# A change to a kernel

A Trainium2 kernel in Tile. Each change is traced through the code before it is run; then its result is given, and at the end why.

## The inputs

From the reference program:

~~~python
D_MODEL = 1024
BATCH = 1
SEQ = 1024
DEPTH = 2
HEAD_DIM = 64
NSA_HEADS = 8
NSA_KV_HEADS = 2
CMP_LEN = 32
CMP_STRIDE = 16
SEL_LEN = 64
SEL_TOPK = 16
NSA_WINDOW = 512
SWA_HEADS = 8
SWA_KV_HEADS = 2
SWA_WINDOW = 128
Q_BLOCK = 128
MLSTM_HEADS = 4
MLSTM_QK_DIM = 128
MLSTM_V_DIM = 256
MLSTM_CHUNK = 64
CONV_WIDTH = 4
FFN_HIDDEN = -(-8 * D_MODEL // (3 * 256)) * 256
RMS_EPS = 1e-6
NEG_INF = -1e30
FORCE_SCORE = 1e9
NSA_REP = NSA_HEADS // NSA_KV_HEADS
SWA_REP = SWA_HEADS // SWA_KV_HEADS
AB_SPLITS = (NSA_HEADS * HEAD_DIM,) + (NSA_KV_HEADS * HEAD_DIM,) * 6 + (NSA_HEADS * 3, SWA_HEADS * HEAD_DIM, SWA_KV_HEADS * HEAD_DIM, SWA_KV_HEADS * HEAD_DIM)
AB_IN = sum(AB_SPLITS)
AB_MIX = (NSA_HEADS + SWA_HEADS) * HEAD_DIM
C_SPLITS = (2 * MLSTM_HEADS * MLSTM_QK_DIM, MLSTM_HEADS * MLSTM_V_DIM, MLSTM_HEADS * MLSTM_V_DIM, MLSTM_HEADS, MLSTM_HEADS)
C_IN = sum(C_SPLITS)
C_MIX = MLSTM_HEADS * MLSTM_V_DIM
kernel_name = 'nsa_swasink_mlstm_hybrid'
~~~

The reference program's inputs, by name, type and shape:

~~~text
x: float32 [1, 1024, 1024]
norm_mix: float32 [2, 1024]
norm_ffn: float32 [2, 1024]
ffn_w_gate: float32 [2, 1024, 2816]
ffn_w_up: float32 [2, 1024, 2816]
ffn_w_down: float32 [2, 2816, 1024]
ab_w_in: float32 [1, 1024, 2072]
ab_gate_bias: float32 [1, 24]
nsa_pos_k: float32 [1, 32, 64]
nsa_pos_v: float32 [1, 32, 64]
nsa_cmp_k_w1: float32 [1, 2048, 64]
nsa_cmp_k_w2: float32 [1, 64, 64]
nsa_cmp_v_w1: float32 [1, 2048, 64]
nsa_cmp_v_w2: float32 [1, 64, 64]
swa_sinks: float32 [1, 8]
ab_w_out: float32 [1, 1024, 1024]
c_w_in: float32 [1, 1024, 3080]
c_conv_w: float32 [1, 4, 1024]
c_conv_b: float32 [1, 1024]
c_igate_bias: float32 [1, 4]
c_fgate_bias: float32 [1, 4]
c_w_out: float32 [1, 1024, 1024]
final_norm: float32 [1024]
~~~

## The kernel

This version passes the check below. Parts that the changes do not touch are left out, as marked.

~~~python
import numpy as np
import concourse.bass as bass
import concourse.tile as tile
from concourse import mybir
from concourse.masks import make_identity
from itertools import chain
F32 = mybir.dt.float32
F32R = mybir.dt.float32r
AF = mybir.ActivationFunctionType
OP = mybir.AluOpType
AX = mybir.AxisListType
PSUM = bass.MemoryType.PSUM
D, T, P, H5 = 1024, 1024, 128, 512
NC = D // P
FFN = 2816
NEG = -1e30
EPS = 1e-6
ORDER = (3, 2, 1, 0)
PAGES = {"h": 16, "k": 20, "w": 12, "f": 16, "q": 8}
PAGE = 520
EB = 12
OX = ((0, 0), (0, 0), (0, 1), (0, 1))
class Net:
    def __init__(self, tc, a, out):
        self.tc, self.nc, self.a, self.out = tc, tc.nc, a, out
        self.attn = False
        self.hq = [None, None]
        self.xq = {}
    def page(self, tag, name, dt=F32, w=H5):
        return self.pg.tile([P, PAGE], dt, name=name, tag=tag, bufs=PAGES[tag])[:, :w]
    def pair(self, tag, name):
        return self.page(tag, name, F32R), self.page(tag, name, F32R)
    def resid(self, hf, c):
        if c % 4 == 0:
            self.hq[hf] = self.pg.tile([P, 4, PAGE], F32, name="r", tag="r", bufs=4)
        return self.hq[hf][:, c % 4, :H5]
    def acc(self, name="acc"):
        if self.attn == "sinks":
            return self.ps.tile([P, H5], F32, name=name, tag="pb", bufs=3)
        if self.attn:
            return self.ps.tile([P, H5], F32, name=name, tag="pa", bufs=2)
        return self.ps.tile([P, H5], F32, name=name, tag="acc", bufs=3)
    def tmp_ps(self, name="tp"):
        if self.attn:
            return self.ps.tile([P, H5], F32, name=name, tag="T", bufs=2)
        return self.ps.tile([P, H5], F32, name=name, tag="tp", bufs=3)
    def setup(self, ctx):
        tc, nc = self.tc, self.nc
        self.cst = ctx.enter_context(tc.tile_pool(name="cst", bufs=1))
        self.wp = ctx.enter_context(tc.tile_pool(name="wp", bufs=2))
        self.pg = ctx.enter_context(tc.tile_pool(name="pg", bufs=1))
        self.sm = ctx.enter_context(tc.tile_pool(name="sm", bufs=4))
        self.ps = ctx.enter_context(tc.tile_pool(name="ps", bufs=4, space=PSUM))
        self.dr = ctx.enter_context(tc.tile_pool(name="dr", bufs=1, space=bass.MemoryType.DRAM))
    def consts(self):
        nc, a = self.nc, self.a
        c = self.cst.tile([P, 5 * PAGE], F32, name="consts")
# ... lines 58 to 64 left out
        rows = self.wp.tile([80, P], F32, name="vrows", tag="vrows", bufs=1)
# ... lines 66 to 75 left out
    def flat(ap):
        n = 1
        for s in ap.shape:
            n *= s
        return bass.AP(tensor=ap.tensor, offset=ap.offset, ap=[[1, n]])
    def v(self, name, i):
        c = self.col[name] + i
        return self.vec[:, c:c + 1]
    def hi_copy(self, out, in_, eng="pool"):
        nc = self.nc
        if eng == "pool":
            nc.gpsimd.tensor_scalar(out, in_, 1.0, 0.0, op0=OP.mult, op1=OP.add)
        elif eng == "act":
            nc.scalar.copy(out, in_)
        else:
            nc.vector.tensor_copy(out, in_)
    def lo_sub(self, out, in_, hi):
        self.nc.vector.tensor_tensor(out, in_, hi.bitcast(F32), op=OP.subtract)
    def parts(self, x, tag, eng, to=None):
        hi, lo = to or self.pair(tag, "hi")
        self.hi_copy(hi, x, eng)
        self.lo_sub(lo, x, hi)
        return hi, lo
    def load_raw(self, src, kc=8):
        st = self.raw_w()
        st = st.rearrange("p k n -> p (k n)").rearrange("p (k n) -> p k n", k=kc)
        self.last_raw = self.nc.sync.dma_start(st, src.rearrange("(k p) n -> p k n", p=P))
        return st
    def load_w(self, src, kc, width=256):
        nc = self.nc
        st = self.raw_w()
        self.last_w = nc.sync.dma_start(st[:, :kc, :width], src.rearrange("(k p) n -> p k n", p=P))
        return [st[:, :kc, i:min(i + P, width)] for i in range(0, width, P)]
    def raw_w(self):
        t = self.wp.tile([P, 4 * PAGE], F32, name="ws", tag="ws")
        return t[:, :2048].rearrange("p (k n) -> p k n", k=8)
    def both_w(self):
        t = self.wp.tile([P, 4 * PAGE], F32R, name="whl", tag="whl")
        return t[:, :2048].rearrange("p (i k n) -> p i k n", i=2, k=8)
    def small_w(self):
        t = self.wp.tile([P, 2 * PAGE], F32R, name="wh", tag="wh", bufs=4)
        return t[:, :1024].rearrange("p (i k n) -> p i k n", i=2, k=4)
# ... lines 118 to 130 left out
    def product(self, ps, w, xs, start=True, stop=True):
        nc = self.nc
        n = len(xs)
        for k, (xh, xl) in enumerate(xs):
            nc.tensor.matmul(ps, w[:, 0, k], xh, start=(start and k == 0), stop=False)
            nc.tensor.matmul(ps, w[:, 0, k], xl, start=False, stop=False)
            nc.tensor.matmul(ps, w[:, 1, k], xh, start=False, stop=(stop and k == n - 1))
    def product_steps(self, ps, w, xs):
        for k in range(0, len(xs), 2):
            for i in (k, k + 1):
                xh, xl = xs[i]
                self.nc.tensor.matmul(ps, w[:, 0, i], xh, start=i == 0, stop=False)
                self.nc.tensor.matmul(ps, w[:, 0, i], xl, start=False, stop=False)
                self.nc.tensor.matmul(ps, w[:, 1, i], xh, start=False, stop=i == len(xs) - 1)
            if k + 2 < len(xs):
                yield
    def load_narrow(self, cols, width):
        nc = self.nc
        st = self.raw_w()
        nc.vector.memset(st[:, :, :width], 0.0)
        for src, c in cols:
            nc.sync.dma_start(st[:, :, c:c + src.shape[1]], src.rearrange("(k p) n -> p k n", p=P))
        w = self.both_w()
        hi = w[:, 0, :, 0:width]
        self.hi_copy(hi, st[:, :, :width], "act")
        self.lo_sub(w[:, 0, :, width:2 * width], st[:, :, :width], hi)
        return w[:, 0, :, 0:2 * width]
    def narrow(self, w, hf, out, n, page):
        nc = self.nc
        width = w.shape[2] // 2
        ps = self.tmp_ps()
        for k, (xh, xl) in enumerate(self.xs[hf]):
            nc.tensor.matmul(ps[:2 * width], w[:, k], xh, start=k == 0, stop=False)
            nc.tensor.matmul(ps[:2 * width], w[:, k], xl, start=False, stop=k == NC - 1)
        rb = self.rb(hf)
        nc.vector.tensor_tensor(page, ps[width:width + n], rb[width:width + n], op=OP.mult)
        nc.vector.tensor_tensor(out, ps[:n], rb[:n], op=OP.mult)
        nc.vector.tensor_add(out, out, page)
    def norm_begin(self):
        self.xs = [[None] * NC for _ in range(2)]
        self.sq = [None, None]
    def rsqrt(self, out, ss):
        nc = self.nc
        nc.vector.tensor_scalar(ss, ss, 1.0 / D, EPS, op0=OP.mult, op1=OP.add)
        nc.scalar.activation(out, ss, AF.Ln)
        nc.scalar.activation(out, out, AF.Exp, scale=-0.5)
        nc.vector.tensor_mul(ss, ss, out)
        nc.vector.scalar_tensor_tensor(ss, ss, -0.5, out, op0=OP.mult, op1=OP.mult)
        nc.vector.scalar_tensor_tensor(out, ss, 1.5, out, op0=OP.add, op1=OP.mult)
    def norm_chunk(self, h, hf, c, gname, gi):
        self.norm_parts(h, hf, c, gname, gi)
        self.square(h, hf)
    def norm_parts(self, h, hf, c, gname, gi):
        nc = self.nc
        g = self.v(gname, gi * NC + c)
        xh, xl = self.xpair(hf)
        self.last_parts = nc.gpsimd.tensor_scalar(xh, h, g, 0.0, op0=OP.mult, op1=OP.add)
        nc.vector.scalar_tensor_tensor(xl, h, g, xh.bitcast(F32), op0=OP.mult, op1=OP.subtract)
        self.xs[hf][c] = (xh, xl)
    def square(self, h, hf):
        nc = self.nc
        if self.sq[hf] is None:
            self.sq[hf] = self.rms[hf]
            nc.scalar.activation(self.sq[hf], h, AF.Square)
        else:
            t = self.page("w", "sqt")
            nc.scalar.activation(t, h, AF.Square)
            nc.vector.tensor_add(self.sq[hf], self.sq[hf], t)
    def norm_end(self):
        self.rbs = [None, None]
    def rb(self, hf):
        if self.rbs[hf] is None:
            nc = self.nc
            p = self.acc("nrm") if self.attn else self.ps.tile([P, H5], F32, name="nrm", tag="ts", bufs=3)
# ... lines 205 to 215 left out
    def times_r(self, out, ps, hf, scale=1.0):
        nc = self.nc
        if scale == 1.0:
            nc.vector.tensor_tensor(out, ps, self.rb(hf), op=OP.mult)
        else:
            nc.vector.scalar_tensor_tensor(out, ps, scale, self.rb(hf), op0=OP.mult, op1=OP.mult)
# ... lines 222 to 225 left out
        def load(hf, i):
            for j in range(4):
                t = self.xt[hf, i, j] = self.page("k", "xt", w=H5)
                nc.sync.dma_start(t, x[hf * H5 + j * P:hf * H5 + (j + 1) * P, i * H5:(i + 1) * H5])
# ... lines 230 to 239 left out
    def begin(self):
        nc, xt = self.nc, self.xt
        self.hs = self.dr.tile([22, P, T], F32, name="hs")
        self.spill = self.dr.tile([NC, P, T], F32, name="spill")
        self.sd = self.dr.tile([11, P, 4, H5], F32, name="sd")
        self.xs = [[None] * NC for _ in range(2)]
        self.rbs = []
        for hf in range(2):
            ss = self.sm.tile([P, 4, 2], F32, name="ss", bufs=1)
# ... lines 249 to 259 left out
            r = self.sm.tile([P, 2, 4], F32, name="r1", bufs=1)
# ... lines 261 to 268 left out
            nc.scalar.copy(rb, p)
            self.rbs.append(rb)
    def attn_consts(self):
        nc, a = self.nc, self.a
        misc = self.misc = self.at.tile([P, 4 * PAGE], F32, name="misc")
        self.misc2 = self.small[:, 0:131]
        self.kvc = self.at.tile([P, 2 * PAGE], F32R, name="kvc")[:, :3 * P]
# ... lines 276 to 291 left out
    def xpair(self, key):
        t = self.xq.pop(key, None)
        if t is None:
            t = self.xq[key] = self.pg.tile([P, 4, PAGE], F32R, name="x", tag="oh" if key == "oh" else "x",
                                              bufs=4 if key == "oh" else 8)
            return t[:, 0, :H5], t[:, 1, :H5]
        return t[:, 2, :H5], t[:, 3, :H5]
    def oxpair(self, hf, i):
        if i == 0:
            self.oq[hf] = self.pg.tile([P, 4, PAGE], F32R, name="ox", tag="ox", bufs=6)
        return self.oq[hf][:, 2 * i, :H5], self.oq[hf][:, 2 * i + 1, :H5]
    def four(self):
        t = self.pg.tile([P, 4, PAGE], F32, name="m", tag="m", bufs=4)
        return [t[:, i, :H5] for i in range(4)]
    def kv_page(self, br, g, i):
        if (br, g) not in self.kv:
            self.kv[br, g] = self.pg.tile([P, 4, PAGE], F32R, name="kv", tag="kv", bufs=6)
        return self.kv[br, g][:, i, :H5]
    def build_k(self, kf, br, hf):
        nc = self.nc
        for g in range(2):
            k = self.kv_page(br, g, hf)
            s, o = slice(64 * g, 64 * g + 64), slice(64 - 64 * g, 128 - 64 * g)
            self.hi_copy(k[s], kf[s], "act")
            self.lo_sub(k[o], kf[s], k[s])
            self.K[br, g, hf] = k
    def build_v(self, vf, br, hf):
        nc = self.nc
        p = self.tmp_ps()
        for j in range(4):
            nc.tensor.transpose(p[:, j * P:(j + 1) * P], vf[:, j * P:(j + 1) * P], self.ident)
        pv = p.rearrange("p (j g d) -> p j g d", j=4, g=2)
        for g in range(2):
            vt = self.kv_page(br, g, 2 + hf)
            vv = vt.rearrange("p (j h d) -> p j h d", j=4, h=2)
            nc.scalar.copy(vv[:, :, 0], pv[:, :, g])
            nc.vector.tensor_tensor(vv[:, :, 1], pv[:, :, g], vv[:, :, 0].bitcast(F32), op=OP.subtract)
            self.V[br, g, hf] = vt
    def ab_in(self):
# ... lines 331 to 333 left out
        self.qs = self.dr.tile([2, 2, H5, T], F32, name="qs")
        self.kvs = {}
        QA, KC, VC, KS, VS, KW, VW, G, QB, KB, VB = (0, 512, 640, 768, 896, 1024, 1152, 1280, 1304, 1816, 1944)
        def q_tile(kind, mt):
            def f(ps, hf):
                q = self.page("w", "qf")
                self.times_r(q, ps, hf, 0.125)
                qh, ql = self.parts(q, "w", "act")
                for i, t in enumerate((qh, ql)):
                    nc.sync.dma_start(self.qs[kind, i, mt * P:(mt + 1) * P, hf * H5:(hf + 1) * H5], t.bitcast(F32))
            return f
        def k_tile(br):
            def f(ps, hf):
                kf = self.page("w", "kf")
                self.times_r(kf, ps, hf)
                self.build_k(kf, br, hf)
            return f
        def v_tile(br):
            def f(ps, hf):
                vf = self.page("w", "vf")
                self.times_r(vf, ps, hf)
                self.build_v(vf, br, hf)
            return f
        def c_tile(kv):
            def f(ps, hf):
                if hf == 0:
                    self.kvs[kv] = self.at.tile([P, 1040], F32, name="kvs", bufs=1)
                for g in range(2):
                    s = slice(64 * g, 64 * g + 64)
                    for q in range(2):
                        nc.vector.tensor_tensor(self.kvs[kv][64 * q:64 * q + 64, g * H5 + hf * 256:g * H5 + (hf + 1) * 256],
                                                ps[s, q::2], self.rb(hf)[s, q::2], op=OP.mult)
                if hf:
                    self.compress(kv)
            return f
        def g_part():
            w = self.load_narrow([(w_in[:, G:G + 24], 0)], 32)
            for hf in range(2):
# ... lines 372 to 379 left out
                nc.vector.tensor_scalar(self.ig[:, hf * 4:hf * 4 + 4].rearrange("p a b -> p (a b)"), p[:, :96],
                                        1.0, None, op0=OP.add)
                yield
        def part(c0, fs):
            ws = self.w_first if c0 == KB else self.load_w(w_in[:, c0:c0 + 256], NC)
            order = [(0, 0), (1, 0), (0, 1), (1, 1)] if c0 == KB else [(0, 0), (0, 1), (1, 0), (1, 1)]
            sw = {}
            for i, hf in order:
                if i not in sw:
                    sw[i] = self.split_w(ws[i])
                ps = self.acc()
                yield from self.product_steps(ps, sw[i], self.xs[hf])
                fs[i](ps, hf)
                yield
        first = [(KB, [k_tile(2), v_tile(2)]), (QB, [q_tile(1, 0), q_tile(1, 1)])]
        second = [(QB + 256, [q_tile(1, 2), q_tile(1, 3)]), (KC, [c_tile(0), c_tile(1)]),
                  (KS, [k_tile(0), v_tile(0)]), (KW, [k_tile(1), v_tile(1)]), (QA, [q_tile(0, 0), q_tile(0, 1)])]
        third = [(QA + 256, [q_tile(0, 2), q_tile(0, 3)])]
        first, second, third = [[part(*x) for x in xs] for xs in (first, second, third)]
        return chain(first[0], g_part(), first[1]), chain(*second), chain(*third)
    def log_sigmoid(self, out, z):
        nc = self.nc
        n = z.shape[0]
        t = self.page("w", "lst")[0:n, 0:z.shape[1]]
        nc.vector.scalar_tensor_tensor(t, z, -1.0, z, op0=OP.mult, op1=OP.min)
        nc.scalar.activation(t, t, AF.Exp)
        nc.scalar.activation(t, t, AF.Ln, bias=1.0)
        nc.vector.scalar_tensor_tensor(out, z, 0.0, t, op0=OP.min, op1=OP.subtract)
    def compress(self, kv):
# ... lines 409 to 429 left out
        nc.scalar.activation(s, ps[:64, :P], AF.Silu, bias=bias)
        po = self.tmp_ps()
        if kv == 0:
            nc.tensor.matmul(po[:64, :P], w2, s, start=True, stop=True)
        for g in range(2):
            if kv == 0:
                c = slice(64 * g, 64 * g + nb)
                k = self.kvc[:, 64 * g:64 * g + 64]
                nc.vector.memset(k.bitcast(F32), 0.0)
                nc.scalar.copy(k[0:64, :nb], po[:64, c])
                nc.vector.tensor_tensor(k[64:128, :nb], po[:64, c], k[0:64, :nb].bitcast(F32), op=OP.subtract)
                self.Kc[g] = k
            else:
                c = slice(64 * g, 64 * g + 64)
                nc.tensor.matmul(po[:nb, c], s[:, 64 * g:64 * g + nb], w2, start=True, stop=True)
                vt = self.kvc[:, P + P * g:2 * P + P * g]
                nc.vector.memset(vt.bitcast(F32), 0.0)
                nc.scalar.copy(vt[:nb, 0:64], po[:nb, c])
                nc.vector.tensor_tensor(vt[:nb, 64:128], po[:nb, c], vt[:nb, 0:64].bitcast(F32), op=OP.subtract)
                self.Vc[g] = vt
    def load_q(self, kind, g, n):
        nc = self.nc
        q = self.pg.tile([P, 2, PAGE], F32R, name="qa", tag="qa", bufs=4)
        qa, qb = q[:, 0, :H5], q[:, 1, :H5]
        for i, t in enumerate((qa, qb)):
            src = self.qs[kind, i, 256 * g:256 * g + 256, n * P:(n + 1) * P].rearrange("(r d) q -> d r q", d=64)
            for k in range(2):
                self.last_q = nc.sync.dma_start(t[64 * k:64 * k + 64].bitcast(F32).rearrange("d (r q) -> d r q", r=4), src)
        return qa, qb
    def key_parts(self, br, g, lo, hi):
        out, at = [], 0
        while lo <= hi:
            hf = lo // 4
            e = min(hi, hf * 4 + 3)
            out.append((self.K[br, g, hf][:, (lo % 4) * P:(e % 4 + 1) * P], at))
            at += (e - lo + 1) * P
            lo = e + 1
        return out
    def units(self, kind, g, n):
        def vals(br, first):
            return [self.V[br, g, j // 4][:, (j % 4) * P:(j % 4 + 1) * P] for j in range(first, n + 1)]
        mks, mkw = (m.rearrange("p a b -> p (a b)") for m in (self.mks, self.mkw))
        if kind == 0:
            first = max(0, n - 4)
            w, ww = (n + 1) * P, (n + 1 - first) * P
            return [(0, [(self.Kc[g], 0)], 64, self.mkc[:, 56 - 8 * n:120 - 8 * n], [self.Vc[g]]),
                    (1, self.key_parts(0, g, 0, n), w, mks[:, 1024 - w:], vals(0, 0)),
                    (2, self.key_parts(1, g, first, n), ww, mkw if n >= 4 else mks[:, 1024 - ww:], vals(1, first))]
        first = max(0, n - 1)
        w = (n + 1 - first) * P
        return [(3, self.key_parts(2, g, first, n), w, self.mkw[:, 0:5:4] if n else self.mkw[:, 4], vals(2, first))]
    def pinned(self, ins):
        return self.tc.keep_in_program_order(ins)
    def scores(self, q, unit, g, n):
        nc = self.nc
        br, parts, w, mask, _ = unit
        qa, qb = q
        st = self.sm.tile([P, 4, 4], F32, name="st", bufs=6)
        es = []
        two = br < 3 and n >= 4
        def tile():
            if two:
                return self.ps.tile([P, 2 * H5], F32, name="S", bufs=2)
            return self.ps.tile([P, H5], F32, name="S1", bufs=3)
        def products(p, at, r):
            for k, c in parts:
                for i, qq in enumerate((qa, qb)):
                    nc.tensor.matmul(p[:, at + c:at + c + k.shape[1]], qq[:, r * P:(r + 1) * P], k,
                                     start=i == 0, stop=i == 1, skip_group_check=True)
        nm, l = st[:, 0], st[:, 1]
        if br == 0:
            p = tile()
            for r in range(4):
                products(p, 64 * r, r)
            yield st, es
            s = p[:, :256].rearrange("p (r k) -> p r k", r=4)
            nc.vector.tensor_tensor(s, s, mask[:, None, :].to_broadcast([P, 4, 64]), op=OP.add)
            nc.vector.tensor_reduce(nm, s, AX.X, OP.max, negate=True)
            if n == 0:
                nc.vector.tensor_scalar(nm, nm, 1e20, None, op0=OP.min)
            ec = self.page("w", "ec", w=256).rearrange("p (r k) -> p r k", r=4)
            for r in range(4):
                nc.scalar.activation(ec[:, r], s[:, r], AF.Exp, bias=nm[:, r:r + 1], accum_out=l[:, r:r + 1])
                es.append(ec[:, r])
            yield st, es
            return
        at = max(0, n - 4) * P if br == 2 and two else 0
        per = 2 if w <= 256 else 1
        ss = []
        for r in range(4):
            if r % per == 0:
                p = tile()
            c = at + r % per * 256
            products(p, c, r)
            s = p[:, c:c + w]
            sv = s.rearrange("p (a b) -> p a b", a=mask.shape[1]) if len(mask.shape) == 3 else s
            nc.vector.tensor_tensor_reduce(sv, sv, mask, -1.0, 1e20, OP.add, OP.min, nm[:, r:r + 1])
            ss.append(s)
            if br < 3:
                if g == 0 and n < 4:
                    if r % per == 0:
                        e2 = self.page("k", "e")
                    e = e2[:, r % per * 256:r % per * 256 + w]
                else:
                    e = self.pg.tile([P, 2 * PAGE], F32, name="e", tag="e", bufs=EB)[:, :w]
                nc.scalar.activation(e, s, AF.Exp, bias=nm[:, r:r + 1], scale=-1.0, accum_out=l[:, r:r + 1])
                es.append(e)
            yield st, es
        if br == 3:
            nc.vector.tensor_tensor(nm, nm, self.sink[:, 1, 4 * g:4 * g + 4], op=OP.min)
            for r in range(4):
# ... lines 541 to 543 left out
                nc.scalar.activation(e, ss[r], AF.Exp, bias=nm[:, r:r + 1], scale=-1.0, accum_out=l[:, r:r + 1])
                es.append(e)
            yield st, es
    def weights(self, unit, g, n, st, es):
        nc = self.nc
        br, _, w, _, _ = unit
        nm, l, t, f = (st[:, i] for i in range(4))
        if br == 3:
            nc.vector.tensor_tensor(t, nm, self.sink[:, 0, 4 * g:4 * g + 4], op=OP.add)
            nc.scalar.activation(t, t, AF.Exp)
            nc.vector.tensor_tensor(t, t, l, op=OP.add)
        else:
            ig = self.ig[:, n, g * 12:(g + 1) * 12].rearrange("p (r b) -> p b r", b=3)[:, br]
            if n == 0:
                nc.vector.scalar_tensor_tensor(t, l, 0.5, ig, op0=OP.max, op1=OP.mult)
            else:
                nc.vector.tensor_tensor(t, l, ig, op=OP.mult)
        nc.vector.reciprocal(f, t)
        for r in range(4):
            self.last_scale = nc.gpsimd.tensor_scalar(es[r][:, :w], es[r][:, :w], f[:, r:r + 1], 0.0, op0=OP.mult, op1=OP.add)
    def values(self, unit, es, po, first, last):
        nc = self.nc
        br, _, w, _, vals = unit
        n = min(P, w)
        late = None
        def products(j, v, eh, el):
            self.pinned(nc.tensor.matmul(po, v[:n], eh[:n], start=first and j == 0, stop=False))
            self.pinned(nc.tensor.matmul(po, v[:n], el[:n], start=False, stop=last and j == len(vals) - 1))
        for j, v in enumerate(vals):
            tp = self.tmp_ps("T")
            for r in range(4):
                t = nc.tensor.transpose(tp[:n, r * P:(r + 1) * P], es[r][:, j * P:j * P + n], self.ident)
                if r == 0:
                    self.pinned(t)
            eh, el = self.pair("k", "eh")
            nc.scalar.copy(eh[:n], tp[:n])
            nc.vector.tensor_tensor(el[:n], tp[:n], eh[:n].bitcast(F32), op=OP.subtract)
            if late:
                products(*late)
            late = j, v, eh, el
            yield
        yield lambda: products(*late)
    def outputs(self, kind, g, n, po):
        nc = self.nc
        t = self.page("w", "ot")
        o = self.page("w", "o", F32R)
        nc.scalar.copy(o[0:64], po[0:64])
        nc.vector.tensor_tensor(t[64:128], po[0:64], o[0:64].bitcast(F32), op=OP.subtract)
        nc.vector.tensor_tensor(o[64:128], po[64:128], t[64:128], op=OP.add)
        r0 = (kind * 8 + 4 * g) * 64
        for i in range(2):
            nc.sync.dma_start(self.os[i, r0:r0 + 256, n * P:(n + 1) * P].rearrange("(r d) q -> d r q", d=64),
                              o[64 * i:64 * i + 64].bitcast(F32).rearrange("d (r q) -> d r q", r=4))
    def blocks(self, todo):
        work, pos = [], []
        for i, b in enumerate(todo):
            sizes = [1, b[2] + 1, min(b[2], 4) + 1] if b[0] == 0 else [min(b[2], 1) + 1]
            for k, size in enumerate(sizes):
                work.append((b, k, k == len(sizes) - 1))
                pos.append((i + sum(sizes[:k]) / sum(sizes), size / sum(sizes)))
        pos += [(len(todo) + i, 1) for i in range(2)]
        qs, done, late = {}, [], None
        def ahead(i):
            if i < len(todo):
                qs[todo[i]] = self.load_q(*todo[i])
        ahead(0)
        ahead(1)
        for i in range(len(work) + 2):
            tiles, sc = iter(()), iter(())
            per = 1
            if i > 1:
                b, k, last = work[i - 2]
                unit = done[i - 2][2]
                if k == 0:
                    po = self.acc("po")
                tiles = self.values(unit, done[i - 2][1], po, k == 0, last)
                per = -(-len(unit[4]) // 4)
            if i < len(work):
                b, j, _ = work[i]
                if j == 0:
                    ahead(todo.index(b) + 2)
                    us = self.units(*b)
                sc = self.scores(qs[b], us[j], b[1], b[2])
            if 0 < i <= len(work):
                st, es, u = done[i - 1]
                self.weights(u, work[i - 1][0][1], work[i - 1][0][2], st, es)
            res, end = None, None
            self.attn = "sinks" if pos[i][0] < 24 else "nsa"
            for r in range(5):
                res = next(sc, res)
                if r == 0 and late:
                    late()
                    late = None
                for k in range(per):
                    x = next(tiles, None)
                    if callable(x):
                        end = x
                    yield pos[i][0] + pos[i][1] * (r * per + k + 1) / (5 * per)
            for x in tiles:
                if callable(x):
                    end = x
            for res in sc:
                pass
            if i < len(work):
                done.append((*res, us[j]))
            if end:
                def late(end=end, args=work[i - 2][0], po=po, last=work[i - 2][2]):
                    end()
                    if last:
                        self.outputs(*args, po)
        late()
    def mixer_ab(self):
        nc, tc = self.nc, self.tc
        self.Kc, self.Vc = {}, {}
        self.attn = "sinks"
        with tc.tile_pool(name="at", bufs=1) as self.at:
            self.attn_consts()
            self.os = self.dr.tile([2, 1024, T], F32, name="os")
            first, second, third = self.ab_in()
            for _ in first:
                pass
            self.h = [[None] * NC for _ in range(2)]
            todo = [(1, g, n) for g in range(2) for n in range(8)]
            todo += [(0, 0, n) for n in range(4)] + [(0, 1, n) for n in range(4)]
            todo += [(0, g, n) for n in range(4, 8) for g in range(2)]
            def squares(steps):
                for done in steps:
                    if done:
                        if done[0] == 0:
                            self.norm_begin()
                            self.norm_end()
                        self.square(self.h[0][done[0]], 0)
                    yield
                self.rb(0)
                yield
            def parts():
                for c in range(NC):
                    with self.tc.issue_after(self.last_scale.ins):
                        self.norm_parts(self.h[0][c], 0, c, "nf", 0)
                    yield
            beside = [(0.0, 0.0, 13.6, 80, second), (14.0, 14.0, 17.8, 16, third),
                      (18.0, 18.6, 26.4, 32, self.ab_out(range(4, 8), (0, 1))),
                      (26.9, 27.8, 31.0, 17, squares(self.ab_out(range(0, 4), (0,)))),
                      (31.8, 32.4, 33.9, 9, self.ab_out(range(0, 2), (1,))), (32.4, 32.4, 33.9, 8, parts())]
            done = [0] * len(beside)
            for at in self.blocks(todo):
                for i, (load, start, end, steps, gen) in enumerate(beside):
                    want = max(steps * (at - start) / (end - start), at >= load)
                    while done[i] < want and next(gen, self) is not self:
                        done[i] += 1
            for _ in chain(*(x[4] for x in beside)):
                pass
            self.attn = False
            last = self.ab_out(range(2, 4), (1,))
            next(last)
            head = self.ffn_head(0)
            next(head)
            self.B = {}
            for step in last:
                if step:
                    self.square(self.h[1][step[0]], 1)
            self.rb(1)
            for hf in range(2):
                self.park(hf)
            self.scaled(0, 1)
            next(head)
            self.scaled(0, 0)
    def ab_out(self, chunks, hfs):
        nc = self.nc
        w_out = self.a["ab_w_out"][0]
        c0, n = chunks[0], len(chunks)
        xs = {hf: [] for hf in hfs}
        for hf in hfs:
            for c in chunks:
                t = self.xpair("oh")
                with self.behind():
                    for i in range(2):
                        nc.sync.dma_start(t[i].bitcast(F32), self.os[i, c * P:(c + 1) * P, hf * H5:(hf + 1) * H5])
                xs[hf].append(t)
        yield
        for c2 in range(4):
            ws = self.load_w(w_out[P * c0:P * (c0 + n), c2 * 256:(c2 + 1) * 256], n)
            for i in range(2):
                c = c2 * 2 + i
                w = self.split_w(ws[i])
                for hf in hfs:
                    if c0 == 4:
                        h = self.h[hf][c] = self.resid(hf, c)
                        with self.behind():
                            nc.sync.dma_start(h, self.spill[c][:, hf * H5:(hf + 1) * H5])
                    h = self.h[hf][c]
                    ps = self.acc()
                    yield from self.product_steps(ps, w, xs[hf])
                    nc.vector.tensor_add(h, h, ps)
                    yield c, hf
    def behind(self):
        return self.tc.issue_after(self.last_q.ins)
# ... lines 741 to 761 left out
    def hid_out(self, u, m, hf):
        return self.nc.sync.dma_start(self.hs[m][:, hf * H5:(hf + 1) * H5], u)
    def gated(self, wg, wu, hf, m):
        nc = self.nc
        pg = self.acc("pg")
        self.product(pg, wg, self.xs[hf])
        self.rb(hf)
        pu = self.acc("pu")
        self.product(pu, wu, self.xs[hf])
        g = self.page("w", "g")
        self.times_r(g, pg, hf)
        self.silu = nc.scalar.activation(g, g, AF.Silu)
        u = self.page("w", "u")
# ... lines 775 to 777 left out
    def ffn_head(self, layer):
        for i in range(2):
            w = [self.split_w(self.load_w(self.a[f"ffn_w_{n}"][layer][:, i * P:(i + 1) * P], NC, P)[0]) for n in ("gate", "up")]
            self.gated(*w, 0, i)
            yield
    def operand(self, name, j, x):
        if j % 2 == 0:
            t = self.pg.tile([P, 4, PAGE], F32R, name="y", tag="y", bufs=16)
            self.B.setdefault(name, [])
            self.B[name] += [(t[:, i, :H5], t[:, i + 1, :H5]) for i in (0, 2)]
        hi, lo = self.B[name][j]
        self.hi_copy(hi, x, "act")
        self.lo_sub(lo, x, hi)
    def scaled(self, layer, hf):
        for k in range(2):
            for j in range(4):
                x = self.h[hf][4 * k + j]
                self.nc.vector.scalar_tensor_tensor(x, x, self.v("nf", layer * NC + 4 * k + j), self.rb(hf),
                                                    op0=OP.mult, op1=OP.mult)
                if hf or k == 0:
                    self.operand(f"B{k + 1}{hf + 1}", j, x)
# ... lines 799 to 816 left out
    def half_parts(self, w):
        t = self.small_w()
        self.hi_copy(t[:, 0], w, "act")
        self.lo_sub(t[:, 1], w, t[:, 0])
        return t
    def half_products(self, ps, w, x, first=True, last=True, t=None):
        nc = self.nc
        if t is None:
            t = self.half_parts(w)
        for k, (xh, xl) in enumerate(x):
            nc.tensor.matmul(ps, t[:, 0, k], xh, start=first and k == 0, stop=False, skip_group_check=True)
            nc.tensor.matmul(ps, t[:, 0, k], xl, start=False, stop=False, skip_group_check=True)
            nc.tensor.matmul(ps, t[:, 1, k], xh, start=False, stop=last and k == 3, skip_group_check=True)
    def wino(self, st, out, between=None):
        nc = self.nc
        a11, a12, a21, a22 = (st[:, 4 * k:4 * k + 4, P * m:P * m + P] for m in range(2) for k in range(2))
        def pair():
            t = self.pg.tile([P, 2, PAGE], F32, name="s", tag="s", bufs=3)
            return [t[:, i, :H5].rearrange("p (k m) -> p k m", k=4) for i in range(2)]
        def combine(t, x, y, op):
            nc.vector.tensor_tensor(t, x, y, op=op)
        def bank():
            return self.ps.tile([P, H5], F32, name="wb", bufs=6)
        def prod(ps, w, n, first=True, t=None):
            self.half_products(ps, w, self.B[n], first, t=t)
        t = [None] * 4
        if between:
            t[0] = self.half_parts(a11)
        s1, s2 = pair()
        combine(s1, a21, a22, OP.add)
        combine(s2, s1, a11, OP.subtract)
# ... lines 848 to 860 left out
        out(0, 0, a, c11)
        s3, s4 = pair()
        combine(s3, a11, a21, OP.subtract)
        prod(b, s3, "T3", False)
# ... lines 865 to 876 left out
    def gated2(self, wg, wu, m, between=None):
        nc = self.nc
        sts = [self.load_raw(w) for w in (wg, wu)]
        def gate(i, hf, c, to):
            self.silu = nc.scalar.activation(to, c, AF.Silu)
        def up(i, hf, c, to):
            nc.vector.tensor_mul(to, g[i][hf], c)
            t = self.hid_out(to, m + i, hf)
            if (i, hf) == (0, 0):
                self.first_up = t
        g = self.wino(sts[0], gate, between)
        self.wino(sts[1], up)
    def gated_rest(self, wg, wu):
        nc = self.nc
        sts = [self.load_raw(w) for w in (wg, wu)]
        for i in range(2):
            p = []
            for st in sts:
                p.append(self.acc("pr"))
                for k in range(2):
                    self.half_products(p[-1], st[:, 4 * k:4 * k + 4, P * i:P * i + P], self.B[f"B{k + 1}2"], k == 0, k == 1)
# ... lines 898 to 901 left out
    def park(self, hf):
        for c in range(NC):
            self.nc.sync.dma_start(self.spill[c][:, hf * H5:(hf + 1) * H5], self.h[hf][c])
    def ffn(self, layer, last, head=False):
        nc, a = self.nc, self.a
        wg, wu, wd = (a[f"ffn_w_{n}"][layer] for n in ("gate", "up", "down"))
        if not head:
            if last:
                self.park_tokens()
            else:
# ... lines 912 to 914 left out
            steps = self.ffn_head(layer)
            next(steps)
            self.scaled(layer, 1)
            next(steps)
            self.scaled(layer, 0)
        self.gated_rest(wg[:, :2 * P], wu[:, :2 * P])
        for m in range(2, 22, 2):
            self.gated2(wg[:, m * P:(m + 2) * P], wu[:, m * P:(m + 2) * P], m, self.sums if m == 2 else None)
            for k in (m // 2 - 1, 10)[:1 + (m == 18)]:
                self.weight_sums(wd, k)
        if last:
            with self.tc.issue_after(self.silu.ins):
                nc.scalar.preload_act_table_set("natural_log_exp_and_others")
        else:
            self.norm_begin()
        self.down(wd, layer, last)
        self.norm_end()
    def park_tokens(self):
        nc = self.nc
        self.tokens = self.dr.tile([T, D], F32, name="tokens")
        for n in range(8):
            for i in range(2):
                p = self.tmp_ps()
                for q in range(4):
                    nc.tensor.transpose(p[:, q * P:(q + 1) * P], self.h[n // 4][i * 4 + q][:, n % 4 * P:(n % 4 + 1) * P],
                                        self.ident)
                t = self.page("w", "ht")
                nc.scalar.copy(t, p)
                nc.sync.dma_start(self.tokens[n * P:(n + 1) * P, i * H5:(i + 1) * H5], t)
    def weight_sums(self, wd, k):
        nc = self.nc
        st = self.raw_w().rearrange("p (j a) b -> p j (a b)", j=2)
        nc.sync.dma_start(st, wd.rearrange("(j k p) n -> k p j n", j=2, p=P)[k])
        a11, a21, a12, a22 = (st[:, j, m * H5:(m + 1) * H5] for j in range(2) for m in range(2))
        t = self.pg.tile([P, 4, PAGE], F32, name="m", tag="m", bufs=4)
        s1, s2, s3, s4 = (t[:, i, :H5] for i in range(4))
        nc.vector.tensor_add(s1, a21, a22)
        nc.vector.tensor_sub(s2, s1, a11)
        nc.vector.tensor_sub(s3, a11, a21)
        nc.vector.tensor_sub(s4, a12, s2)
        nc.sync.dma_start(self.sd[k], t[:, :, :H5])
    def down_block(self, k, hf):
        out = []
        for i in range(0, 11, 4):
            n = min(4, 11 - i)
            t = self.pg.tile([P, 4, PAGE], F32, name="hb", tag="hb", bufs=12)
            nc = self.nc
            with self.tc.issue_after(self.first_up.ins):
                self.last_hb = nc.sync.dma_start(t[:, :n, :H5], self.hs[11 * k + i:11 * k + i + n, :, hf * H5:(hf + 1) * H5]
                                                 .rearrange("k p t -> p k t"))
            out.append(t)
        return out
    def down_product(self, ps, a, b, last, first, end):
        nc = self.nc
        xo, wo = {}, {}
        def mm(i, k):
            s = slice(i * P, i * P + P)
            (xh, xl), (wh, wl) = xo[k], wo[k]
            if last:
                parts = (xh[:, s], wh), (xl[:, s], wh), (xh[:, s], wl)
            else:
                parts = (wh[:, s], xh), (wh[:, s], xl), (wl[:, s], xh)
            for q, (l, r) in enumerate(parts):
                nc.tensor.matmul(ps[i], l, r, start=first and k == 0 and q == 0, stop=end and k == 10 and q == 2,
                                 skip_group_check=True)
        for k in range(0, 11, 2):
# ... lines 981 to 985 left out
            for src, to, tag, eng in ((b(k, n), xo, "xo", "act"), (st[:, k % 4:k % 4 + n], wo, "wo", "pool")):
                t = self.pg.tile([P, 4, PAGE], F32R, name=tag, tag=tag, bufs=3)
# ... lines 988 to 1000 left out
    def down(self, wd, layer, last):
        nc = self.nc
        add, sub = nc.vector.tensor_add, nc.vector.tensor_sub
        def rows(k, m):
            return lambda i, n: wd[k * 1408 + i * P:k * 1408 + (i + n) * P, m * H5:(m + 1) * H5].rearrange("(k p) d -> p k d", p=P)
        def sums(i):
            return lambda k, n: self.sd[k:k + n, :, i].rearrange("k p d -> p k d")
        def raw(b):
            return lambda k, n: b[k // 4][:, k % 4:k % 4 + n, :H5]
        def diff(out, x, y):
            def f(k, n):
                o, p, q = (raw(b)(k, n) for b in (out, x, y))
                sub(o, p, q)
                return o
            return f
        def bank():
            return [self.ps.tile([P, H5], F32, name="dn", bufs=8) for _ in range(4)]
        if last:
            f = self.a["final_norm"]
            fin = self.rms
            ss = self.sm.tile([P, 8, 4], F32, name="fs", bufs=1)
        h = {}
        def residual(m, hf):
            with self.tc.issue_after(self.last_dn.ins):
                if last:
                    t = self.pg.tile([P, 4, PAGE], F32, name="ht", tag="ht", bufs=4)
                    src = self.tokens[hf * H5:(hf + 1) * H5, m * H5:(m + 1) * H5].rearrange("(i p) d -> p i d", p=P)
                else:
                    t = self.pg.tile([P, 4, PAGE], F32, name="r", tag="r", bufs=4)
                    src = self.spill[4 * m:4 * m + 4, :, hf * H5:(hf + 1) * H5].rearrange("c p t -> p c t")
                nc.sync.dma_start(t[:, :, :H5], src)
            h[m, hf] = [t[:, i, :H5] for i in range(4)]
            return h[m, hf]
        def done(m, hf, i):
            x = h[m, hf][i]
            if last:
                n = hf * 4 + i
                nc.scalar.activation(self.page("w", "sqf"), x, AF.Square, accum_out=ss[:, n, m:m + 1])
                if (m, hf) in ((0, 1), (1, 0)):
                    self.final(n, (h[0, hf][i], h[1, hf][i]), ss[:, n], fin)
            else:
                c = 4 * m + i
                nc.sync.dma_start(self.spill[c][:, hf * H5:(hf + 1) * H5], x)
                self.norm_chunk(x, hf, c, "nm", layer + 1)
# ... lines 1045 to 1086 left out
    def final(self, n, h, ss, fin):
        nc = self.nc
        nc.vector.tensor_add(ss[:, 2:3], ss[:, 0:1], ss[:, 1:2])
        self.rsqrt(ss[:, 3:4], ss[:, 2:3])
        for i in range(2):
            if i or n < 4:
                nc.vector.scalar_tensor_tensor(h[i], h[i], ss[:, 3:4], fin[i], op0=OP.mult, op1=OP.mult)
            else:
                nc.scalar.activation(h[i], h[i], AF.Copy, scale=ss[:, 3:4])
                nc.gpsimd.tensor_tensor(h[i], h[i], fin[i], op=OP.mult)
            nc.sync.dma_start(self.out[0, n * P:(n + 1) * P, i * H5:(i + 1) * H5], h[i])
    def mixer_c(self):
        with self.tc.tile_pool(name="ml", bufs=1) as self.ml:
            self.c_body()
        self.mix_out(self.a["c_w_out"][0], 1, self.ox)
    def c_gates(self):
# ... lines 1103 to 1105 left out
        ml = lambda shape, name: self.ml.tile(shape, F32, name=name)
# ... lines 1107 to 1171 left out
        self.Md = self.dr.tile([32, P], F32, name="Md")
# ... lines 1173 to 1180 left out
        for i, _ in enumerate(self.c_in(0)):
# ... lines 1182 to 1192 left out
        for _ in self.c_og(3):
            pass
    def c_in(self, h):
# ... lines 1196 to 1201 left out
        for i in range(2):
# ... lines 1203 to 1205 left out
            for hf in range(2):
# ... lines 1207 to 1213 left out
                if i == 0 and hf == 0:
                    qk = self.pg.tile([P, 4, PAGE], F32, name="qk", tag="qk", bufs=2)
# ... lines 1216 to 1227 left out
        va4 = self.pg.tile([P, 4, PAGE], F32, name="va", tag="va", bufs=2)
# ... lines 1229 to 1248 left out
    def c_rec(self, h):
        nc = self.nc
        C = self.C[:, h % 2 * 258:h % 2 * 258 + 257]
        for hf in range(2):
            rec = self.pg.tile([P, 4, PAGE], F32, name="rec", tag="rec", bufs=2)
# ... lines 1254 to 1276 left out
            for j in range(4):
# ... lines 1278 to 1283 left out
                pn = self.ps.tile([P, H5], F32, name="pn", tag="ts", bufs=3)[:, :257]
                nc.tensor.matmul(pn, e[:, s], va, start=True, stop=True)
                if n:
                    pi = self.ps.tile([P, H5], F32, name="pi", tag="ts", bufs=3)[:, :257]
# ... lines 1288 to 1299 left out
                den = self.sm.tile([P, 2], F32, name="den")
# ... lines 1301 to 1307 left out
            for i in range(2):
# ... lines 1309 to 1311 left out
                if i == 0 and hf == 0:
                    o4 = self.pg.tile([P, 4, PAGE], F32, name="o", tag="o", bufs=3)
                o = self.o[2 * h + i, hf] = o4[:, 2 * i + hf, :H5]
                nc.scalar.copy(o, p)
    def c_og(self, h):
        nc = self.nc
        ws = self.load_w(self.a["c_w_in"][0][:, 2048 + h * 256:2048 + (h + 1) * 256], NC)
        for i in range(2):
            w = self.split_w(ws[i])
            c = 2 * h + i
            for hf in range(2):
                ps = self.acc()
                self.product(ps, w, self.xs[hf])
                if i == 0 and hf == 0:
                    og4 = self.pg.tile([P, 4, PAGE], F32, name="og", tag="og", bufs=1)
# ... lines 1327 to 1333 left out
    def run(self):
        from contextlib import ExitStack
        with ExitStack() as ctx:
            self.setup(ctx)
            self.loads()
            self.begin()
            self.mixer_ab()
            self.ffn(0, False, True)
            self.mixer_c()
            self.ffn(1, True)
_INS = ["x", "norm_mix", "norm_ffn", "ffn_w_gate", "ffn_w_up", "ffn_w_down", "ab_w_in", "ab_gate_bias", "nsa_pos_k",
        "nsa_pos_v", "nsa_cmp_k_w1", "nsa_cmp_k_w2", "nsa_cmp_v_w1", "nsa_cmp_v_w2", "swa_sinks", "ab_w_out", "c_w_in",
        "c_conv_w", "c_conv_b", "c_igate_bias", "c_fgate_bias", "c_w_out", "final_norm"]
def kernel(**inputs):
# ... lines 1348 to 1350 left out
    arrays, args = {}, {}
    for name in _INS:
        x = np.ascontiguousarray(inputs[name])
        arrays[f"in_{name}"] = x
        args[name] = nc.dram_tensor(f"in_{name}", x.shape, mybir.dt.from_np(x.dtype), kind="ExternalInput").ap()
    out = nc.dram_tensor("out", (1, T, D), F32, kind="ExternalOutput").ap()
# ... lines 1357 to 1361 left out
~~~

## The check

Each version is built for the chip and then run in the instruction-level simulator with its race detector on. The run must end, and the outputs must be finite and agree with the reference within bounds. A version can fail by a data race, a semaphore race, a deadlock, NaN or inf, wrong values, a read of memory that it has not written, or a refusal by the build. The simulator fills memory that was never written with NaN and refuses most reads of bytes that still belong to an earlier tile. Tile gives a tile its slot at its first write; tiles of one tag take their slots in the order in which the code first writes them, while other ready work may be reordered; a deadlock over slots is found when the kernel is built.

## Change 1, to the kernel above

~~~diff
--- before.py
+++ after.py
@@ -507,7 +507,7 @@
             nc.vector.tensor_reduce(nm, s, AX.X, OP.max, negate=True)
             if n == 0:
                 nc.vector.tensor_scalar(nm, nm, 1e20, None, op0=OP.min)
-            ec = self.page("w", "ec", w=256).rearrange("p (r k) -> p r k", r=4)
+            ec = self.pg.tile([P, 2 * PAGE], F32, name="ec", tag="e", bufs=EB)[:, :256].rearrange("p (r k) -> p r k", r=4)
             for r in range(4):
                 nc.scalar.activation(ec[:, r], s[:, r], AF.Exp, bias=nm[:, r:r + 1], accum_out=l[:, r:r + 1])
                 es.append(ec[:, r])
@@ -561,32 +561,33 @@
         nc.vector.reciprocal(f, t)
         for r in range(4):
             self.last_scale = nc.gpsimd.tensor_scalar(es[r][:, :w], es[r][:, :w], f[:, r:r + 1], 0.0, op0=OP.mult, op1=OP.add)
-    def values(self, unit, es, po, first, last):
+    def values(self, unit, es, po, first, last, pending, after):
         nc = self.nc
         br, _, w, _, vals = unit
         n = min(P, w)
-        late = None
         def products(j, v, eh, el):
             self.pinned(nc.tensor.matmul(po, v[:n], eh[:n], start=first and j == 0, stop=False))
             self.pinned(nc.tensor.matmul(po, v[:n], el[:n], start=False, stop=last and j == len(vals) - 1))
+            if last and j == len(vals) - 1:
+                after()
         for j, v in enumerate(vals):
             tp = self.tmp_ps("T")
             for r in range(4):
                 t = nc.tensor.transpose(tp[:n, r * P:(r + 1) * P], es[r][:, j * P:j * P + n], self.ident)
                 if r == 0:
                     self.pinned(t)
-            eh, el = self.pair("k", "eh")
+            t = self.pg.tile([P, 2, PAGE], F32R, name="eh", tag="eh", bufs=6)
+            eh, el = t[:, 0, :H5], t[:, 1, :H5]
             nc.scalar.copy(eh[:n], tp[:n])
             nc.vector.tensor_tensor(el[:n], tp[:n], eh[:n].bitcast(F32), op=OP.subtract)
-            if late:
-                products(*late)
-            late = j, v, eh, el
+            pending.append(lambda j=j, v=v, eh=eh, el=el: products(j, v, eh, el))
+            if len(pending) > 2:
+                pending.pop(0)()
             yield
-        yield lambda: products(*late)
     def outputs(self, kind, g, n, po):
         nc = self.nc
-        t = self.page("w", "ot")
-        o = self.page("w", "o", F32R)
+        t = self.pg.tile([P, 2, PAGE], F32R, name="ot", tag="eh", bufs=6)
+        o, t = t[:, 0, :H5], t[:, 1, :H5].bitcast(F32)
         nc.scalar.copy(o[0:64], po[0:64])
         nc.vector.tensor_tensor(t[64:128], po[0:64], o[0:64].bitcast(F32), op=OP.subtract)
         nc.vector.tensor_tensor(o[64:128], po[64:128], t[64:128], op=OP.add)
@@ -602,7 +603,7 @@
                 work.append((b, k, k == len(sizes) - 1))
                 pos.append((i + sum(sizes[:k]) / sum(sizes), size / sum(sizes)))
         pos += [(len(todo) + i, 1) for i in range(2)]
-        qs, done, late = {}, [], None
+        qs, done, pending = {}, [], []
         def ahead(i):
             if i < len(todo):
                 qs[todo[i]] = self.load_q(*todo[i])
@@ -616,7 +617,7 @@
                 unit = done[i - 2][2]
                 if k == 0:
                     po = self.acc("po")
-                tiles = self.values(unit, done[i - 2][1], po, k == 0, last)
+                tiles = self.values(unit, done[i - 2][1], po, k == 0, last, pending, lambda b=b, po=po: self.outputs(*b, po))
                 per = -(-len(unit[4]) // 4)
             if i < len(work):
                 b, j, _ = work[i]
@@ -627,31 +628,21 @@
             if 0 < i <= len(work):
                 st, es, u = done[i - 1]
                 self.weights(u, work[i - 1][0][1], work[i - 1][0][2], st, es)
-            res, end = None, None
+            res = None
             self.attn = "sinks" if pos[i][0] < 24 else "nsa"
             for r in range(5):
                 res = next(sc, res)
-                if r == 0 and late:
-                    late()
-                    late = None
                 for k in range(per):
-                    x = next(tiles, None)
-                    if callable(x):
-                        end = x
+                    next(tiles, None)
                     yield pos[i][0] + pos[i][1] * (r * per + k + 1) / (5 * per)
-            for x in tiles:
-                if callable(x):
-                    end = x
+            for _ in tiles:
+                pass
             for res in sc:
                 pass
             if i < len(work):
                 done.append((*res, us[j]))
-            if end:
-                def late(end=end, args=work[i - 2][0], po=po, last=work[i - 2][2]):
-                    end()
-                    if last:
-                        self.outputs(*args, po)
-        late()
+        for late in pending:
+            late()
     def mixer_ab(self):
         nc, tc = self.nc, self.tc
         self.Kc, self.Vc = {}, {}
@@ -684,7 +675,7 @@
             beside = [(0.0, 0.0, 13.6, 80, second), (14.0, 14.0, 17.8, 16, third),
                       (18.0, 18.6, 26.4, 32, self.ab_out(range(4, 8), (0, 1))),
                       (26.9, 27.8, 31.0, 17, squares(self.ab_out(range(0, 4), (0,)))),
-                      (31.8, 32.4, 33.9, 9, self.ab_out(range(0, 2), (1,))), (32.4, 32.4, 33.9, 8, parts())]
+                      (32.3, 32.4, 33.9, 9, self.ab_out(range(0, 2), (1,))), (32.4, 32.4, 33.9, 8, parts())]
             done = [0] * len(beside)
             for at in self.blocks(todo):
                 for i, (load, start, end, steps, gen) in enumerate(beside):
~~~

### Trace

1. The hunks in order.
 - `scores`: the compressed-branch tile `ec` leaves tag "w" (one 2080 B page) for tag "e" (4160 B, `EB` = 12).
 - `values`: new parameters `pending`, `after`; the pair eh/el leaves tag "k" for a new tag "eh" (one 4160 B tile, 6 bufs); products are queued two deep across units.
 - `outputs`: `t` and `o` leave "w" and become halves of one "eh" tile.
 - `blocks`: `late` and `end` are replaced by the FIFO `pending`, drained after the loop.
 - `mixer_ab`: one load position moves from 31.8 to 32.3.

2. The `ec` view. `[:, :256].rearrange("p (r k) -> p r k", r=4)` has the old shape, [128, 4, 64]. The four activations write `ec[:, r]` over all 128 partitions and 64 columns. `weights` reads `es[r][:, :w]` with w = 64, and `values` reads `es[r][:, 0:64]`. All bytes read are written first, so the view is right.

3. Does the "e" tag run short of slots? For n >= 4, any three consecutive units are one compressed unit (1 tile), one selected (4) and one window (4): 9 live tiles, against 12. In blocks 16 to 19 the selected and window tiles still come from "k", so only `ec` tiles use "e" there. Slots return when a unit's transposes are done. The cap holds.

4. Late binding. `pending.append(lambda j=j, v=v, eh=eh, el=el: products(...))` fixes the tile values. `products` reads `po`, `first`, `last`, `n`, `vals` and `after` from its own `values` call, and each unit has its own call. `after` is `lambda b=b, po=po`, so the later rebinding of `b` to `work[i]` does no harm. The name `t` is reused for the transpose instruction and then the tile, but `self.pinned(t)` comes before the rebinding. Closed by the default arguments.

5. Accumulation order. For work k with m values, pushes are j = 0..m-1, and the FIFO pops them in that order, across units too. `start=first and j == 0` is true only for the compressed unit (or an SWA block's only unit), `stop` on the last product of the block. The next block's first product pops after the previous `after()`, so two `po` groups never interleave. Each is a full-bank [P, H5] tile, so one group's first matmul clears no other group's bits, which the Trainium skill's PSUM page describes as cleared over the bank.

6. Slots of "eh". At push m the pairs m-2, m-1 and m are live, then m-2 is consumed. If m-2 ends a block, `outputs` takes one more tile. That is 4 live, and the store of `o` can hold an older output tile: 5 of 6. Tile m+1 waits at worst for tile m-5. Can the waited tile depend on tile m+1? Its products need at most the pinned transposes of pair m-3, which come earlier. No cycle lies inside this tag.

7. Operands of `outputs`. `o` is F32R and `t` is `t[:, 1, :H5].bitcast(F32)`. Writes: `o[0:64]`, `t[64:128]`, then `o[64:128]` from PSUM and `t[64:128]`. Reads of `t` stay in 64:128 and the DMAs read `o` in both halves, all written. The add has one PSUM and one SBUF input, one PSUM input being what VectorE allows. Unwritten `t[0:64]` is never read.

8. DRAM order: are the `os` rows written, in code order, before each `ab_out` load? Work numbers: SWA blocks are works 0 to 15; blocks 16 to 31 have three works each, from work 16.
 - Load at 18.0 needs block 15. Work 15 runs its values at i = 17 (position 16.33). Its last product leaves after two more pushes: work 16 at i = 18, work 17 at i = 19, position 17.0. Before 18.0.
 - Load at 26.9 needs block 23, works 37 to 39. Work 39 runs at i = 41; work 40 pushes once at i = 42, and work 41 first pushes at i = 43, position 25.0. Before 26.9.
 - The third load, chunks 0 and 1 with hf = 1, needs group 0, n = 4 to 7, the last being block 30 (works 58 to 60). Work 60 runs at i = 62, leaving j = 3 and 4 queued. Work 61 at i = 63 pops j = 3. At i = 64 `pos` is (32, 1), and work 62 has 8 values, `per` = 2: the first `next(tiles)` pops j = 4 and calls `outputs`, before the yield of 32 + 1/10 = 32.1. The old 31.8 would have loaded during i = 63, too early; 32.3 is later than 32.1.
 - Block 31 leaves in the final drain, `for late in pending`, two entries, with `after` in the second. The load of chunks 2 and 3 with hf = 1 is `next(last)`, after the loop.

9. PSUM at the switch to "nsa". Eight banks: S takes 4, "pa" 2, "T" 2; before, S1 3, "pb" 3, "T" 2. `po` of block 23 was taken as "pb" at i = 39 and now lives until i = 43. Its last product is pinned after the transposes of work 41's first value, which need the scales of work 41, hence all four S tiles of work 41. So S must advance while one "pb" bank is held. 8 - 1 - 2 = 5 banks remain for S and "pa"; one S tile of two banks suffices, since each is released after its exponential. Side products in "pa" are released by `nc.vector.tensor_add(h, h, ps)`, independent of `po`. `po` of block 24 is first written only after block 23's outputs. No cycle is forced, though room is tighter here than before.

10. "pb" during SWA. `po` of one block holds one of 3 slots; `part` tiles use the others and are read at once by `fs[i](ps, hf)`. The next `po` is first written after the previous outputs. Block 15's outputs now need works 16 and 17, whose K and V come from `second`, whose last step is emitted by 13.6. That closes it.

11. SBUF room. Tag "eh" may add 6 * 4160 = 24,960 B. Caps of "x" 66,560, "oh" 33,280, "r" 33,280, "kv" 49,920, "e" 49,920, "k" 41,600, "w" 24,960 and "qa" 16,640 already sum to 316,160, above the usable size, and the passing kernel builds; room is therefore shared over time, and no static total can be formed. The same change takes eh/el out of "k" and ec, t, o out of "w". Could `ec` in block 16 lack 4160 B while "x" is live, with `third` stuck behind `po`? It would need a full arena then; `attn_consts` and `consts` are partly left out, so this cannot be shown. It stays the open risk.

12. Forecast. Code order into `os`, accumulation order, slot counts and operands all close. The riskiest new access is the load of `os` for group 0, hf = 1, closed by 32.3 lying after the 32.1 at which block 30's `outputs` is emitted. The remaining doubt is a slot deadlock from the added 4160 B tiles or the longer-held `po`, possible but not shown. A pass is the likelier result.

Verdict before the run: it passes the check (chance of passing: 66 in 100).

### Result

The version passed the check. It also gave the right result on a Trainium2 chip.

## Why change 1 passed

A near version produced NaN or inf:

~~~text
NonfiniteError: os_375 has 16384 nan elements, 25%
~~~

From that version to this one:

~~~diff
--- before.py
+++ after.py
@@ -676,5 +676,5 @@
                       (18.0, 18.6, 26.4, 32, self.ab_out(range(4, 8), (0, 1))),
                       (26.9, 27.8, 31.0, 17, squares(self.ab_out(range(0, 4), (0,)))),
-                      (32.0, 32.4, 33.9, 9, self.ab_out(range(0, 2), (1,))), (32.4, 32.4, 33.9, 8, parts())]
+                      (32.3, 32.4, 33.9, 9, self.ab_out(range(0, 2), (1,))), (32.4, 32.4, 33.9, 8, parts())]
             done = [0] * len(beside)
             for at in self.blocks(todo):
~~~

The weakest place is the early load of `self.os` for `self.ab_out(range(0, 2), (1,))`. Products now leave through `if len(pending) > 2: pending.pop(0)()`, so a block's `outputs` is emitted later than before.

That load needs group 0, n = 7, which is block 30 (works 58 to 60). Work 60 leaves two products queued at i = 62. Work 61 has one value and pops only j = 3 at i = 63. The first value of work 62, at i = 64, pops j = 4 and calls `after()`, just before the yield of 32.1.

At i = 63 the yields run from 31 + 10/14 up to 32.0. With 32.0, `at >= load` can therefore hold one yield before the store is emitted. The near version's message fits exactly: one chunk of 128 x 512 has 65536 elements, and the missing 128 columns of n = 7 are 16384, or 25%.

A load at 32.3 comes after the 32.1 yield. A load issued before its store in code order does not wait for it, and the simulator fills unwritten memory with NaN. In the passing kernel 31.8 was safe, since `late()` ran at `r == 0` of i = 63.

The trace in hindsight. The forecast was right. Step 8 decided it: its 32.1 for block 30's `outputs` recounts correctly, and the near version's NaN confirms that boundary. Step 6 is false in "Tile m+1 waits at worst for tile m-5": output tiles share the tag. In the SWA run the order is P3 P4 O1 P5 P6 O2 P7; if the slots come round in that order, P7 waits for P3, which is pair m-3; its products are popped at push m-1, still earlier, so no cycle. The build's success settles the doubts over PSUM in step 9 and room in step 11 for this version; step 11 rested on `attn_consts` and `consts`, which are partly left out.

To carry over. When a change delays the store of a block through a queue, recount at which yield that store is now emitted, and compare it with the position at which each reader's load is emitted, down to the last yield of the preceding iteration.
